# A change to a kernel

A Trainium2 kernel in Tile for eight cores. Each change is traced through the code before it is run; then its result is given, and at the end why.

## The inputs

From the reference program:

~~~python
D_MODEL = 1024
BATCH = 1
SEQ = 1024
DEPTH = 1
BRANCH_WIDTH = D_MODEL // 2
HEAD_DIM = 64
N_BRANCH = 4
CONV_WIDTH_A = BRANCH_WIDTH
CONV_K = 3
NSA_HEADS = BRANCH_WIDTH // HEAD_DIM
NSA_KV_GROUPS = 2
NSA_REP = NSA_HEADS // NSA_KV_GROUPS
NSA_WIDTH = NSA_HEADS * HEAD_DIM
KV_WIDTH = NSA_KV_GROUPS * HEAD_DIM
CMP_BLOCK = 32
CMP_STRIDE = 16
SLC_BLOCK = 64
SLC_TOPN = 16
WIN = 512
Q_BLOCK = 128
NEG = -1e30
FORCE = 1e6
POOL_WINDOWS = (2, 4, 8, 16)
POOL_GROUPS = len(POOL_WINDOWS)
POOL_GROUP_DIM = BRANCH_WIDTH // POOL_GROUPS
POOL_WIDTH = BRANCH_WIDTH
SGU_CHUNK = 128
SGU_GROUPS = 4
SGU_WIDTH = BRANCH_WIDTH
SGU_GROUP_DIM = SGU_WIDTH // SGU_GROUPS
D_FF = 2816
FF_CONV_K = 3
RMS_EPS = 1e-6
IN_SPLITS = (CONV_WIDTH_A, CONV_WIDTH_A, CONV_WIDTH_A, NSA_WIDTH, 6 * KV_WIDTH, 3 * NSA_HEADS,
             POOL_WIDTH, 2 * SGU_WIDTH, N_BRANCH * D_MODEL)
N_IN = sum(IN_SPLITS)
kernel_name = 'hybrid_gated_parallel_mixer'
_drawn_inputs = setup_float32
def setup_float32(seed: int = 0) -> dict:
    key = jax.random.key(0)
    k = jax.random.split(key, 20)
    f32 = jnp.float32
    nrm = lambda kk, shape: jax.random.normal(kk, shape, f32)
    L = DEPTH
    return {
        'x': nrm(k[0], (BATCH, SEQ, D_MODEL)),
        'norm1_g': 1.0 + 0.1 * nrm(k[1], (L, D_MODEL)),
        'w_in': nrm(k[2], (L, D_MODEL, N_IN)) * D_MODEL ** -0.5,
        'conv_a_w': nrm(k[3], (L, CONV_K, CONV_WIDTH_A)) * CONV_K ** -0.5,
        'qk_norm_g': 1.0 + 0.1 * nrm(k[4], (L, 4, HEAD_DIM)),
        'cmp_pe': 0.5 * nrm(k[5], (L, 2, CMP_BLOCK, HEAD_DIM)),
        'cmp_w1': nrm(k[6], (L, 2, CMP_BLOCK * HEAD_DIM, HEAD_DIM)) * (CMP_BLOCK * HEAD_DIM) ** -0.5,
        'cmp_w2': nrm(k[7], (L, 2, HEAD_DIM, HEAD_DIM)) * HEAD_DIM ** -0.5,
        'pool_w': nrm(k[8], (L, POOL_GROUPS, POOL_GROUP_DIM, POOL_GROUP_DIM)) * POOL_GROUP_DIM ** -0.5,
        'pool_scale': 1.0 + 0.1 * nrm(k[9], (L, POOL_WIDTH)),
        'sgu_norm_g': 1.0 + 0.1 * nrm(k[10], (L, SGU_WIDTH)),
        'sgu_w': nrm(k[11], (L, SGU_GROUPS, SGU_CHUNK, SGU_CHUNK)) * SGU_CHUNK ** -0.5,
        'sgu_b': 1.0 + 0.1 * nrm(k[12], (L, SGU_GROUPS, SGU_CHUNK)),
        'w_branch': nrm(k[13], (L, N_BRANCH, BRANCH_WIDTH, D_MODEL)) * BRANCH_WIDTH ** -0.5,
        'w_o': nrm(k[14], (L, D_MODEL, D_MODEL)) * D_MODEL ** -0.5,
        'norm2_g': 1.0 + 0.1 * nrm(k[15], (L, D_MODEL)),
        'w_up': nrm(k[16], (L, D_MODEL, 2 * D_FF)) * D_MODEL ** -0.5,
        'conv_ff_w': nrm(k[17], (L, FF_CONV_K, D_FF)) * FF_CONV_K ** -0.5,
        'w_down': nrm(k[18], (L, D_FF, D_MODEL)) * D_FF ** -0.5,
    }
def setup_float32(seed=0):
    import zlib
    import numpy as np
    out = dict(_drawn_inputs(seed))
    spreads = {}
    factors = {'qk_norm_g': 8.0, 'sgu_norm_g': 2.76}
    for name, (base, spread) in spreads.items():
        noise = np.random.default_rng([zlib.crc32(name.encode()), seed]).standard_normal(out[name].shape)
        drawn = base * np.exp(spread * noise) if base else spread * noise
        out[name] = __import__('jax').numpy.asarray(drawn.astype(out[name].dtype))
    for name, factor in factors.items():
        out[name] = (out[name] * factor).astype(out[name].dtype)
    return out
def setup_inputs():
    return {k: jnp.asarray(v).astype(jnp.bfloat16) for k, v in setup_float32(0).items()}
~~~

## The kernel

This version passes the check below. Parts that the changes do not touch are left out, as marked.

~~~python
import ml_dtypes
import numpy as np
from contextlib import ExitStack
from concourse import bass, mybir
from concourse.libnrt import PhysicalAddress, get_dma_mask_from_physical, logical_to_physical_core_id
F32 = mybir.dt.float32
BF = mybir.dt.bfloat16
ACT = mybir.ActivationFunctionType
OP = mybir.AluOpType
AX = mybir.AxisListType
GROUPS = [list(range(8))]
NEG = -1e30
# ... lines 13 to 15 left out
def _consts():
    p = np.arange(128)[:, None]
    f = np.arange(128)[None, :]
    ident = (p == f).astype(np.float32)
# ... lines 20 to 29 left out
    main = np.concatenate([mu, mut, me, met, tril, mc, mct], axis=1)
# ... lines 31 to 33 left out
    aux = np.zeros((8, 128, 28), np.float32)
# ... lines 35 to 41 left out
def kernel(tc, ins, outs):
    nc = tc.nc
    out = outs[0]
    V, S, PE, PL = nc.vector, nc.scalar, nc.tensor, nc.gpsimd
# ... lines 46 to 48 left out
    d_main = nc.inline_tensor(bf(main_np), name="c_main")
# ... lines 50 to 52 left out
    pid = nc.sync.partition_id()
# ... lines 54 to 60 left out
    def dma(o, i, eng=None, chain=0, after=None):
        ins_ = (eng or nc.sync).dma_start(out=o, in_=i)
        if after is not None:
            tc.add_manual_dep(ins_.ins, after.ins.name, dep, reason="behind the exchange")
        if chain:
            if len(wq) >= chain:
                tc.add_manual_dep(ins_.ins, wq[-chain].ins.name, dep, reason="throttle")
            wq.append(ins_)
        return ins_
    CH = 3
    with ExitStack() as es:
# ... lines 72 to 74 left out
        wk = p1.enter_context(tc.sbuf_pool(name="wk", bufs=1))
# ... lines 76 to 78 left out
        def mmt(nm="mm"):
            return pp.tile([128, 512], F32, name=nm, tag="mm", bufs=6)
        def tpt(nm="tp"):
            return pp.tile([128, 1024], BF, name=nm, tag="tp", bufs=1)
        xt = cst.tile([128, 1024], BF, name="xt")
        ident = cst.tile([128, 128], BF, name="ident")
        prg = cst.tile([8, 128], BF, name="prg")
        g1t = cst.tile([128, 8], F32, name="g1t")
# ... lines 87 to 89 left out
        prow = cst.tile([64, 128], BF, name="prow")
        V.memset(prow[:], 0.0)
        prf = cst.tile([128, 64], F32, name="prf")
# ... lines 93 to 98 left out
        PL.memset(mhalf[:], -0.5)
        def whalf(nm):
            return wp.tile([128, 2048], BF, name=nm, tag="W")
        def wcols(nm, c0, n, ch=CH, after=None):
            r = []
            for u in range(2):
                v_ = whalf("%s_%d" % (nm, u))[:, 0:4 * n].rearrange("p (k n) -> p k n", k=4)
                dma(v_, w_in[512 * u:512 * u + 512, bass.ds(c0, n) if not isinstance(c0, int) else slice(c0, c0 + n)].rearrange("(k p) n -> p k n", p=128), chain=ch, after=after)
                r += [v_[:, k, :] for k in range(4)]
            return r
        w_kva = wcols("w_kva", 2048, 512, 0)
        w_kvb = wcols("w_kvb", 2560, 280, 0)
        wac = cst.tile([128, 8, 5, 64], BF, name="wac")
        def load_wac(i, **kw):
            c0 = (512, 1024, 0, 2840)[i]
            dma(wac[:, :, i, :], w_in[:, bass.ds(pid * 64 + c0, 64)].rearrange("(k p) n -> p k n", p=128), **kw)
        load_wac(0)
        load_wac(1)
        cmain = cst.tile([128, 5 * 128 + 512 + 1024], BF, name="cmain")
        MU, MUT, ME, MET, TRIL = [cmain[:, i * 128:(i + 1) * 128] for i in range(5)]
        MC = cmain[:, 640:1152].rearrange("p (i n) -> p i n", i=8)
        MCT = cmain[:, 1152:2176]
        aux = cst.tile([128, 28], F32, name="aux")
        anyv = aux[:, 0:8]
        R1 = cst.tile([128, 8, 262], BF, name="R1")
        R2 = cst.tile([128, 8, 384], BF, name="R2")
        H = cst.tile([128, 8, 8, 128], BF, name="H")
        TG = cst.tile([128, 8, 4, 128], BF, name="TG")
        ACr = cst.tile([128, 8, 128], BF, name="ACr")
        OB = cst.tile([128, 8, 64], BF, name="OB")
        KC = cst.tile([128, 128], BF, name="KC")
# ... lines 130 to 136 stand in the diff
            inc = cc.remote_dma_broadcast_einops(dst, src, remote_sem=cc.sems[i], **kw)
            cc.wait_inc(cc.sems[i], inc, acquire=acq)
        A2A = dict(rearrange="R p S f -> S p R f")
        AG = dict(repeat="R p f -> S p R f")
        w1bd = wk.tile([128, 32, 128], BF, name="w1bd", tag="Pm0")
        V.memset(w1bd[0:64, :, 64:128], 0.0)
        PL.memset(w1bd[64:128, :, 0:64], 0.0)
        pe_n = cst.tile([32, 2, 64], BF, name="pe_n")
        w2t = cst.tile([128, 128], BF, name="w2t")
        V.memset(w2t[:], 0.0)
        order = [0, 2, 3, 1]
        ident2 = cst.tile([128, 128], BF, name="ident2")
        V.tensor_scalar(out=ident2[:], in0=ident[:], scalar1=2.0, scalar2=None, op0=OP.mult)
        tp = tpt()
        PE.transpose(tp[:, 0:8], prg[:], ident[0:8, 0:8])
        V.tensor_copy(g1t[:], tp[:, 0:8])
        g1 = g1t[:].unsqueeze(2)
        st = cst.tile([128, 2], F32, name="st")
        rst = cst.tile([128, 1], F32, name="rst")
        junk = wk.tile([128, 1024], BF, name="junk", tag="t2")
        S.activation(junk[:], xt[:], ACT.Square, accum_out=st[:, 0:1])
        V.tensor_scalar(out=st[:, 1:2], in0=st[:, 0:1], scalar1=1.0 / 1024, scalar2=1e-6, op0=OP.mult, op1=OP.add)
        r0pow = PL.tensor_tensor(out=rst[:], in0=st[:, 1:2], in1=mhalf[:, 0:1], op=OP.pow)
        hn = wk.tile([128, 1024], BF, name="hn", tag="t1")
# ... lines 161 to 177 stand in the diff
                            (20, ins["pool_scale"][0].rearrange("(k p) -> k p", p=128))):
                dma(prow[r0:r0 + src.shape[0], :], src, eng=nc.gpsimd)
            dma(prow[32:36, 0:64], ins["qk_norm_g"][0], eng=nc.gpsimd)
            for u in range(2):
                dma(prow[36:39, 64 * u:64 * u + 64], ins["conv_a_w"][0], eng=nc.gpsimd)
        kva, kvb = mmt("kva"), mmt("kvb")
        for k in range(8):
            PE.matmul(kva[:], hM[k], w_kva[k], start=k == 0, stop=k == 7)
        cvn = wk.tile([128, 2, 2, 64], BF, name="cvn")
        S.copy(cvn[:].rearrange("p g i d -> p i g d"), kva[:, 0:256].rearrange("p (i g d) -> p i g d", i=2, g=2))
        for k in range(8):
            PE.matmul(kvb[:, 0:280], hM[k], w_kvb[k], start=k == 0, stop=k == 7)
        B1 = wk.tile([128, 8, 262], BF, name="B1", tag="B1")
        B2 = wk.tile([64, 8, 384], BF, name="B2", tag="B2")
        with tc.issue_after(r0pow.ins):
            PL.memset(B1[:, :, 192:193], 1.0)
            PL.memset(B1[:, :, 257:258], 1.0)
            PL.memset(B1[:, :, 261:262], 0.0)
        tpc = pp.tile([128, 1024], BF, name="tpc", tag="o", bufs=1)
        for g in range(2):
            kv_end = PE.transpose(tpc[:, g * 128:(g + 1) * 128], cvn[:, g].rearrange("p i d -> p (i d)"), ident[:])
        V.tensor_copy(B1[:, 0:4, 0:128], tpc[:, 0:128].unsqueeze(1).to_broadcast([128, 4, 128]))
        V.tensor_copy(B1[:, 4:8, 0:128], tpc[:, 128:256].unsqueeze(1).to_broadcast([128, 4, 128]))
        for g in range(2):
            S.copy(B1[:, 4 * g:4 * g + 4, 128:192], kva[:, 384 + 64 * g:448 + 64 * g].unsqueeze(1).to_broadcast([128, 4, 64]))
        ge = wk.tile([128, 24], F32, name="ge")
        S.activation(ge[:], kvb[:, 256:280], ACT.Exp, scale=-1.0)
        V.tensor_scalar(out=ge[:], in0=ge[:], scalar1=1.0, scalar2=None, op0=OP.add)
        V.reciprocal(ge[:], ge[:])
        V.tensor_copy(B1[:, :, 258:261], ge[:].rearrange("p (h c) -> p h c", h=8))
        V.tensor_copy(B1[:, 0:4, 193:257], kvb[:, 128:192].unsqueeze(1).to_broadcast([128, 4, 64]))
# ... lines 209 to 215 stand in the diff
        dma(KC[64:67, :], d_kc[:, :])
# ... lines 217 to 222 stand in the diff
        S.activation(sq[:, 10:12, :], kvb[:, 0:128].rearrange("p (g d) -> p g d", g=2), ACT.Square)
        def rsq(a, b):
            V.tensor_reduce(out=rq[:, a:b], in_=sq[:, a:b, :], axis=AX.X, op=OP.add)
            V.tensor_scalar(out=rq[:, a:b], in0=rq[:, a:b], scalar1=1.0 / 64, scalar2=1e-6, op0=OP.mult, op1=OP.add)
            PL.tensor_tensor(out=rq[:, a:b], in0=rq[:, a:b], in1=mhalf[:, 0:b - a], op=OP.pow)
        qn = wk.tile([128, 8, 64], BF, name="qn")
        kn = wk.tile([128, 4, 64], BF, name="kn")
        rsq(8, 12)
        V.tensor_tensor(out=kn[:, 0:2, :], in0=kva[:, 256:384].rearrange("p (g d) -> p g d", g=2),
                        in1=rq[:, 8:10].unsqueeze(2).to_broadcast([128, 2, 64]), op=OP.mult)
        V.tensor_tensor(out=kn[:, 2:4, :], in0=kvb[:, 0:128].rearrange("p (g d) -> p g d", g=2),
# ... lines 234 to 248 stand in the diff
                            in1=rq[:, 0:8].unsqueeze(2).to_broadcast([128, 8, 64]), op=OP.mult)
            yield
            tpk = tpt("tpk")
            with tc.issue_after(q_last.ins):
                for i in range(4):
                    PE.transpose(tpk[0:64, i * 128:(i + 1) * 128], kn[:, i, :], ident[:])
            for i in range(4):
                ty, g = i // 2, i % 2
                o_, i_ = B2[:, 4 * g:4 * g + 4, 128 + 128 * ty:256 + 128 * ty], tpk[0:64, i * 128:(i + 1) * 128].unsqueeze(1).to_broadcast([64, 4, 128])
                V.tensor_scalar(out=o_, in0=i_, scalar1=prf[0:64, 34 + ty:35 + ty], scalar2=None, op0=OP.mult)
            yield
            yield
            tpq = pp.tile([128, 1024], BF, name="tpq", tag="o", bufs=1)
            for h in range(8):
                PE.transpose(tpq[0:64, h * 128:(h + 1) * 128], qn[:, h, :], ident[:])
            S.activation(B2[:, :, 0:128], tpq[0:64, :].rearrange("p (h s) -> p h s", h=8), ACT.Copy, scale=prf[0:64, 32:33])
            xchg(cc1, 1, R2[0:64], B2[:], [R2[0:64]], **A2A)
            yield
        ACs = wk.tile([128, 8, 128], BF, name="ACs")
        ub = wk.tile([128, 514], F32, name="ub")
# ... lines 269 to 285 stand in the diff
                if hb == 0:
                    S.copy(ub[hi, 0:2], ub[lo, 512:514])
                    S.copy(wac[:, :, 4, :], wac[:, :, 2, :])
            for hb in range(2):
                p_bp = mmt("pbp")
                me_, ot = (lo, hi) if hb == 0 else (hi, lo)
                for k in range(8):
                    PE.matmul(p_bp[:], wac[:, k, 2 + hb:4 + hb, :], H[:, 4 * hb:4 * hb + 4, k, :], start=k == 0, stop=k == 7)
                    if k % 4 == 3:
                        yield
                S.copy(pl[ot, 16:528], p_bp[ot])
                S.copy(ab[me_], p_bp[me_])
                if hb == 0:
                    S.copy(pl[lo, 0:16], pl[hi, 512:528])
        def mix(a_, b_, na=1, nb=1):
            for n_, _ in enumerate(a_):
# ... lines 302 to 323 stand in the diff
        dma(poolw[64:128], ins["pool_w"][0].rearrange("g (u c) d -> c (g u) d", u=2), after=a2a2)
        hid = wk.tile([128, 64], BF, name="hid")
        def cmp_head():
            S.copy(w1bd[0:64, :, 0:64], w1c[0:64])
            V.tensor_copy(w1bd[64:128, :, 64:128], w1c[64:128])
            peT = cst.tile([128, 32], BF, name="peT")
            tpp = tpt("tpp")
            with tc.issue_after(ac_last[0].ins):
                PE.transpose(tpp[:, 0:32], pe_n[:].rearrange("l j d -> l (j d)"), ident[0:32, 0:32])
            V.tensor_copy(peT[:], tpp[:, 0:32])
            yield
            pb = mmt("pb")
            for l in range(32):
                PE.matmul(pb[:, 0:1], w1bd[:, l, :], peT[:, l:l + 1], start=l == 0, stop=l == 31)
            peb = cst.tile([128, 2], F32, name="peb")
            V.tensor_copy(peb[:, 0:1], pb[:, 0:1])
            V.tensor_scalar(out=peb[:, 1:2], in0=pb[:, 0:1], scalar1=0.5, scalar2=None, op0=OP.mult)
            yield
            CT = wk.tile([128, 1024], BF, name="CT", tag="t1")
            V.tensor_copy(CT[:].rearrange("p (r s) -> p r s", r=8), R1[:, :, 0:128])
            yield
            hc = mmt("hc")
            for l in range(32):
                PE.matmul(hc[:, 0:63], w1bd[:, l, :], CT[:, l:l + 16 * 62 + 1:16], start=l == 0, stop=l == 31)
            ct = wk.tile([128, 64], F32, name="ct")
            th = wk.tile([128, 64], F32, name="th")
            S.activation(th[:, 0:63], hc[:, 0:63], ACT.Tanh, scale=0.5, bias=peb[:, 1:2])
            V.tensor_scalar(out=ct[:, 0:63], in0=hc[:, 0:63], scalar1=peb[:, 0:1], scalar2=0.5, op0=OP.add, op1=OP.mult)
            V.scalar_tensor_tensor(out=hid[:, 0:63], in0=th[:, 0:63], scalar=1.0, in1=ct[:, 0:63], op0=OP.add, op1=OP.mult)
            yield
            yield
# ... lines 355 to 361 left out
        def cmp_tail():
            kvc = mmt("kvc")
            PE.matmul(kvc[0:63, 0:128], hid[:, 0:63], w2t[:], start=True, stop=True)
            V.tensor_copy(VC[0:63, 0:64], kvc[0:63, 64:128])
            S.activation(kcs[0:63, :], kvc[0:63, 0:64], ACT.Square, accum_out=rk[0:63, 0:1])
            V.tensor_scalar(out=rk[0:63, 1:2], in0=rk[0:63, 0:1], scalar1=1.0 / 64, scalar2=1e-6, op0=OP.mult, op1=OP.add)
            PL.tensor_tensor(out=rk[0:63, 0:1], in0=rk[0:63, 1:2], in1=mhalf[0:63, 0:1], op=OP.pow)
            V.tensor_scalar(out=kcn[0:63, :], in0=kvc[0:63, 0:64], scalar1=rk[0:63, 0:1], scalar2=None, op0=OP.mult)
            yield
            yield
            tpkc = tpt("tpkc")
            PE.transpose(tpkc[0:64, 0:63], kcn[0:63, :], ident[0:63, 0:63])
            V.tensor_scalar(out=KC[0:64, 0:63], in0=tpkc[0:64, 0:63], scalar1=prf[0:64, 33:34], scalar2=None, op0=OP.mult)
            yield
# ... lines 376 to 378 left out
        def smax_chunk(i, typ, j0, j1, dst):
            ps = mmt("smx")
# ... lines 381 to 393 left out
        def att_max(hb):
            pms[hb] = pm = wk2.tile([128, 4, 3, 2], F32, name="pm")
            NMXs[hb] = NMX = wk2.tile([128, 4, 67], BF, name="NMX")
            with tc.issue_after(r0pow.ins):
                PL.memset(NMX[:, :, 0:64], 0.0)
            for qi in range(4):
                i = 4 * hb + qi
                for typ in range(2):
                    lo = 0 if typ == 0 else max(0, i - 4)
                    if hb == 0:
                        smax_chunk(i, typ, lo, i + 1, pm[:, qi, typ, 0:1])
                    else:
                        mid = 4 if typ == 0 else lo + 3
                        smax_chunk(i, typ, lo, mid, pm[:, qi, typ, 0:1])
                        smax_chunk(i, typ, mid, i + 1, pm[:, qi, typ, 1:2])
                    yield
        def att_neg(hb):
            pm, NMX = pms[hb], NMXs[hb]
            nch = 1 + hb
            psc = mmt("psc")
            for qi in range(4):
                i = 4 * hb + qi
                PE.matmul(psc[:, qi * 64:(qi + 1) * 64], qT(i), KC[:, 0:64], start=True, stop=False)
                PE.matmul(psc[:, qi * 64:(qi + 1) * 64], ident[:], MC[:, i, :], start=False, stop=True)
            V.tensor_reduce(out=NMX[:, :, 66:67], in_=psc[:, 0:256].rearrange("p (q n) -> p q n", q=4),
                            axis=AX.X, op=OP.max, negate=True)
            V.tensor_reduce(out=NMX[:, :, 64:66], in_=pm[:, :, 0:2, 0:nch], axis=AX.X, op=OP.max, negate=True)
            yield
            pn = mmt("pn")
            for qi in range(4):
                PE.matmul(pn[0:67, qi * 128:(qi + 1) * 128], NMX[:, qi, :], ident[:], start=True, stop=True)
            V.tensor_copy(R2[64:67, 4 * hb:4 * hb + 4, 0:128], pn[64:67, :].rearrange("p (q s) -> p q s", q=4))
            yield
        Pms = [None, None]
        Pcs = [None, None]
        def att_exp(hb):
            Pms[hb] = Pm = wk.tile([128, 2, 4 * hb + 4, 512], BF, name="Pm%d" % hb, tag="Pm%d" % hb)
            Pcs[hb] = Pc = wk2.tile([128, 512], BF, name="Pc")
            for j in range(4 * hb + 4):
                for typ in range(2):
# ... lines 434 to 438 left out
                    ps = mmt("sT")
# ... lines 440 to 450 left out
            ps = mmt("sTc")
# ... lines 452 to 455 left out
        def att_pv(hb):
            Pm, Pc = Pms[hb], Pcs[hb]
            for qp in range(2):
                po = mmt("po")[:, 0:390].rearrange("p (u b d) -> p u b d", u=2, b=3)
                i0 = 4 * hb + 2 * qp
                for u in range(2):
                    i = i0 + u
                    qs = slice((2 * qp + u) * 128, (2 * qp + u + 1) * 128)
                    for typ in range(2):
                        lo = 0 if typ == 0 else max(0, i - 4)
# ... lines 466 to 482 left out
        brT = [None] * 4
        def br_d():
# ... lines 485 to 488 left out
            V.tensor_tensor(out=WT[:], in0=tpw[:, 0:512].rearrange("p (g t) -> p g t", g=4),
                            in1=TRIL.unsqueeze(1).to_broadcast([128, 4, 128]), op=OP.mult)
            psv, psu = mmt("psv"), mmt("psu")
            for k in range(8):
                PE.matmul(psv[:], hM[k], wsv[k], start=k == 0, stop=k == 7)
                if k % 4 == 3:
                    yield
            for c in range(4):
                for k in range(8):
                    PE.matmul(psu[:, c * 128:(c + 1) * 128], wsu[k][:, c * 128:(c + 1) * 128], hM[k], start=k == 0, stop=k == 7)
                yield
            vg = wk.tile([128, 512], F32, name="vg")
            S.activation(vg[:], psv[:], ACT.Gelu)
            uT = wk.tile([128, 4, 128], BF, name="uT")
            S.activation(uT[:].rearrange("p c s -> p (c s)"), psu[:], ACT.Gelu)
            ms = cst.tile([128, 4], F32, name="ms")
            vsq = wk.tile([128, 512], BF, name="vsq")
            S.activation(vsq[:], vg[:], ACT.Square, accum_out=ms[:, 0:1])
            V.tensor_scalar(out=ms[:, 1:2], in0=ms[:, 0:1], scalar1=1.0 / 512, scalar2=1e-6, op0=OP.mult, op1=OP.add)
            PL.tensor_tensor(out=ms[:, 2:3], in0=ms[:, 1:2], in1=mhalf[:, 0:1], op=OP.pow)
            vb = wk.tile([128, 512], BF, name="vb")
            V.tensor_scalar(out=vb[:], in0=vg[:], scalar1=ms[:, 2:3], scalar2=None, op0=OP.mult)
            yield
            yield
            ps = mmt("pmix")
            for g in range(4):
                PE.matmul(ps[:, g * 128:(g + 1) * 128], vb[:, g * 128:(g + 1) * 128], WT[:, g, :], start=True, stop=True)
            mx = wk.tile([128, 4, 128], F32, name="mx")
            for g in range(4):
                V.scalar_tensor_tensor(out=mx[:, g, :], in0=ps[:, g * 128:(g + 1) * 128], scalar=prf[:, 16 + g:17 + g],
                                       in1=bB[:, g, :], op0=OP.mult, op1=OP.add)
            odT = cst.tile([128, 4, 128], BF, name="odT")
# ... lines 521 to 562 stand in the diff
                V.tensor_copy(oaT[64 * u:64 * u + 64], ACr[0:64, u:8:2, :])
            brT[0] = oaT
            ps = mmt("pc")
            for r in range(8):
                PE.matmul(ps[:, (r // 2) * 128:(r // 2 + 1) * 128], poolw[64:128, r, :], ACr[64:128, r, :],
                          start=r % 2 == 0, stop=r % 2 == 1)
            ocT = cst.tile([128, 4, 128], BF, name="ocT")
            V.tensor_tensor(out=ocT[:], in0=ps[:].rearrange("p (g s) -> p g s", g=4),
                            in1=prf[:, 20:24].unsqueeze(2).to_broadcast([128, 4, 128]), op=OP.mult)
            brT[2] = ocT
            yield
        M = cst.tile([128, 8, 128], F32, name="M")
# ... lines 575 to 580 stand in the diff
                v_ = whalf("wb%d%d" % (br, u))[:].rearrange("p (k n) -> p k n", k=2)
                dma(v_, ins["w_branch"][0, br, 256 * u:256 * u + 256, :].rearrange("(k p) n -> p k n", p=128), chain=CH)
                r += [v_[:, 0, :], v_[:, 1, :]]
            wbs[br] = r
        def merge(n_):
            br = order[n_]
            wb = wbs[br]
            for dh in range(2):
                pb_ = mmt("pbr")
# ... lines 590 to 596 stand in the diff
                ms_ = M[:, 4 * dh:4 * dh + 4, :]
                if n_ == 0:
                    V.scalar_tensor_tensor(out=ms_, in0=g_, scalar=1.0, in1=p4, op0=OP.add, op1=OP.mult)
                else:
                    tm = tms[:, dh]
                    V.scalar_tensor_tensor(out=tm, in0=g_, scalar=1.0, in1=p4, op0=OP.add, op1=OP.mult)
                    dst = Mb[:, 4 * dh:4 * dh + 4, :] if n_ == 3 else ms_
                    (V if n_ == 3 else PL).tensor_add(dst, ms_, tm)
        for br in order:
            load_wb(br)
        wo = []
        for hf in range(2):
            r = []
            for u in range(2):
                v_ = whalf("wo%d%d" % (hf, u))[:].rearrange("p (k n) -> p k n", k=4)
# ... lines 612 to 637 stand in the diff
        mix(pv_, fill, 4)
        xchg(cc1, 6, OB[:], OS[:], [OB[:]], **A2A)
        for _ in fill:
            pass
        obT = cst.tile([128, 4, 128], BF, name="obT")
        tpo = tpt("tpo")
        for c in range(4):
            PE.transpose(tpo[:, c * 128:(c + 1) * 128], OB[:, 2 * c:2 * c + 2, :].rearrange("p h d -> p (h d)"), ident[:])
        V.tensor_copy(obT[:].rearrange("p c s -> p (c s)"), tpo[:, 0:512])
        brT[1] = obT
# ... lines 648 to 650 left out
        for i in range(2):
            dma(wu[:, :, i, :], w_up[:, bass.ds(pid * 352 + 2816 * i, 352)].rearrange("(k p) n -> p k n", p=128), chain=CH)
        Hf = H[:].rearrange("p r k s -> p (r k s)")
        H2 = [Hf[:, 4096 * i:4096 * i + 4096].rearrange("p (r k s) -> p r k s", r=8, k=4) for i in range(2)]
        FO = [Hf[:, 4096 * i:4096 * i + 4096].rearrange("p (r f) -> p r f", r=8) for i in range(2)]
        for _ in merge(3):
            pass
        x2 = wf.tile([128, 1024], F32, name="x2")
        jk2 = wf.tile([128, 1024], BF, name="jk2")
        s2 = cst.tile([128, 8], F32, name="s2")
# ... lines 661 to 680 stand in the diff
                else:
# ... lines 682 to 689 stand in the diff
            S.activation(jk2[:, cs], x2[:, cs], ACT.Square, accum_out=s2[:, hf:hf + 1])
        h2_sent = mark()
        V.tensor_add(s2[:, 2:3], s2[:, 0:1], s2[:, 1:2])
        V.tensor_scalar(out=s2[:, 3:4], in0=s2[:, 2:3], scalar1=1.0 / 1024, scalar2=1e-6, op0=OP.mult, op1=OP.add)
        PL.tensor_tensor(out=s2[:, 4:5], in0=s2[:, 3:4], in1=mhalf[:, 0:1], op=OP.pow)
        rhl = cst.tile([128, 2], BF, name="rhl")
        V.tensor_copy(rhl[:, 0:1], s2[:, 4:5])
        V.tensor_sub(rhl[:, 1:2], s2[:, 4:5], rhl[:, 0:1])
        pr = mmt("pr")
        PE.matmul(pr[0:2, 0:128], rhl[:], ident[:], start=True, stop=True)
        rr = cst.tile([2, 128], BF, name="rr")
        V.tensor_copy(rr[:], pr[0:2, 0:128])
        xchg(cc1, 9, RX, rr[:], [RX], **AG)
# ... lines 703 to 708 left out
        for a, (m0, mn) in enumerate(MT):
            dma(cfw[0:mn, a, :], ins["conv_ff_w"][0, :, m0:m0 + mn].rearrange("j p -> p j"), after=h2_sent)
# ... lines 711 to 713 left out
        for a, (m0, mn) in enumerate(MT):
            r = []
            for i in range(4):
                v_ = whalf("wd%d%d" % (a, i))[:].rearrange("p (r n) -> p r n", r=2)
                dma(v_[0:mn], wd_r[m0:m0 + mn, 2 * i:2 * i + 2, :], chain=CH, after=h2_sent)
# ... lines 719 to 734 left out
        def up_tail(a, hb):
            m0, mn = MT[a]
            pg, pu = banks[a, hb]
            if hb == 0:
                gss[a] = wf.tile([128, 1026], F32, name="gs", bufs=2)
                ATs[a] = wf.tile([128, 8, 128], BF, name="AT", bufs=2)
                V.memset(gss[a][:, 0:2], 0.0)
            gs, AT = gss[a], ATs[a]
            c0 = 512 * hb
# ... lines 744 to 763 left out
        for hb in range(2):
# ... lines 765 to 767 left out
        for hb in range(2):
# ... lines 769 to 772 left out
        def to_rank0(i, c0, n, src):
            fo = FO[c0 // 512][:, :, c0 % 512:c0 % 512 + n]
            for arm in tc.SwitchCoreId([mybir.EngineType.Pool, mybir.EngineType.SP], n=128):
# ... lines 776 to 779 left out
                if r:
                    cc1.remote_dma(fo[:, r, :], src, remote_sem=cc1.sems[i], pid=root.pnc, routing_id=root.rid,
                                   dma_engine_mask=mask(r))
                else:
                    cc1.wait_inc(cc1.sems[i], sum(bin(mask(c)).count("1") for c in range(1, 8)), acquire=[fo])
# ... lines 785 to 788 left out
        def down(i, a):
            c0, n = pieces[i]
            mn = MT[a][1]
            ps = dn[i][:, 0:n]
# ... lines 793 to 803 left out
~~~

## The check

Each version is built for the chip and then run in the instruction-level simulator with its race detector on. The run must end, and the outputs must be finite and agree with the reference within bounds. A version can fail by a data race, a semaphore race, a deadlock, NaN or inf, wrong values, a read of memory that it has not written, or a refusal by the build. The simulator fills memory that was never written with NaN and refuses most reads of bytes that still belong to an earlier tile. Tile gives a tile its slot at its first write; tiles of one tag take their slots in the order in which the code first writes them, while other ready work may be reordered; a deadlock over slots is found when the kernel is built.

## Change 1, to the kernel above

~~~diff
--- before.py
+++ after.py
@@ -130,7 +130,7 @@
         RX = R1[0:2, :, 0:128]
         ARs = [R2[:, :, 128 * a:128 * a + 128] for a in range(3)]
         cc1 = es.enter_context(tc.collective(
-            replica_groups=GROUPS, shared_outs=[R1[:], R2[:], H[:], TG[:], ACr[:], OB[:]], sems=16))
+            replica_groups=GROUPS, shared_outs=[R1[:], R2[:], H[:], TG[:], ACr[:], OB[:]], sems=17))
         V.memset(R2[64:128, :, :], 0.0)
         V.memset(KC[:], 0.0)
         def xchg(cc, i, dst, src, acq, **kw):
@@ -161,17 +161,21 @@
         V.tensor_scalar(out=hn[:], in0=xt[:], scalar1=rst[:], scalar2=None, op0=OP.mult)
         hT = cst.tile([128, 8, 128], BF, name="hT")
         tph = pp.tile([128, 1024], BF, name="tph", tag="o", bufs=1)
+        tph2 = tpt("tph2")
         for k in range(8):
-            PE.transpose(tph[:, k * 128:(k + 1) * 128], hn[:, k * 128:(k + 1) * 128], ident[:])
-        for u in range(2):
-            V.tensor_tensor(out=hT[:, 4 * u:4 * u + 4], in0=tph[:, 512 * u:512 * u + 512].rearrange("p (k s) -> p k s", k=4),
-                            in1=g1[:, 4 * u:4 * u + 4].to_broadcast([128, 4, 128]), op=OP.mult)
-        xchg(cc1, 2, H[:].rearrange("p r k s -> p r (k s)"), hT[:].rearrange("p k s -> p (k s)"), [H[:]], **AG)
+            PE.transpose((tph if k < 4 else tph2)[:, k % 4 * 128:(k % 4 + 1) * 128], hn[:, k * 128:(k + 1) * 128], ident[:])
+        V.tensor_tensor(out=hT[:, 0:4], in0=tph[:, 0:512].rearrange("p (k s) -> p k s", k=4),
+                        in1=g1[:, 0:4].to_broadcast([128, 4, 128]), op=OP.mult)
+        for k in range(4, 8):
+            S.activation(hT[:, k, :], tph2[:, (k - 4) * 128:(k - 3) * 128], ACT.Copy, scale=g1t[:, k:k + 1])
+        for u, sem in ((0, 2), (1, 16)):
+            xchg(cc1, sem, H[:, :, 4 * u:4 * u + 4, :].rearrange("p r k s -> p r (k s)"),
+                 hT[:, 4 * u:4 * u + 4].rearrange("p k s -> p (k s)"), [H[:, :, 4 * u:4 * u + 4, :]], **AG)
         hsent = mark()
         hM = [hT[:, k, :] for k in range(8)]
-        w_q = wcols("w_q", 1536, 512, 0, after=hsent)
         load_wac(2, after=hsent)
         load_wac(3, after=hsent)
+        wm = wcols("wm", pid * 512 + 4376, 512, 0, after=hsent)
         with tc.issue_after(r0pow.ins):
             for r0, src in ((8, ins["norm2_g"][0].rearrange("(k p) -> k p", p=128)),
                             (16, ins["sgu_norm_g"][0].rearrange("(k p) -> k p", p=128)),
@@ -209,7 +213,7 @@
         S.copy(B1[:, 4:8, 193:257], kvb[:, 192:256].unsqueeze(1).to_broadcast([128, 4, 64]))
         xchg(cc1, 0, R1[:], B1[:], [R1[:]], **A2A)
         a2a1 = mark()
-        wm = wcols("wm", pid * 512 + 4376, 512, after=a2a1)
+        w_q = wcols("w_q", 1536, 512, 0, after=a2a1)
         dma(cmain[:, 0:640], d_main[:, 0:640], after=a2a1)
         dma(aux[:], d_aux[bass.ds(pid * 128, 128), :], after=a2a1)
         dma(R2[64:67, :, :], d_krows[:, :].rearrange("a (r f) -> a r f", r=8), after=a2a1)
@@ -217,6 +221,11 @@
         dma(pe_n[:], ins["cmp_pe"][0].rearrange("j l d -> l j d"))
         for j in range(2):
             dma(w2t[64 * j:64 * j + 64, 64 * j:64 * j + 64], ins["cmp_w2"][0, j])
+        w1c = whalf("w1c")[:].rearrange("p (l f) -> p l f", l=32)
+        for j in range(2):
+            dma(w1c[64 * j:64 * j + 64], ins["cmp_w1"][0, j].rearrange("(l d) f -> d l f", d=64), chain=CH)
+        dma(cmain[:, 640:2176], d_main[:, 640:2176], chain=CH)
+        wsv = wcols("wsv", 3864, 512)
         sq = wk.tile([128, 12, 64], F32, name="sq")
         rq = cst.tile([128, 12], F32, name="rq")
         S.activation(sq[:, 8:10, :], kva[:, 256:384].rearrange("p (g d) -> p g d", g=2), ACT.Square)
@@ -234,15 +243,9 @@
                         in1=rq[:, 10:12].unsqueeze(2).to_broadcast([128, 2, 64]), op=OP.mult)
         def q_part():
             qps = mmt("qps")
-            with tc.issue_after(ac_last[0].ins):
+            with tc.issue_after(gate_last[0].ins):
                 for k in range(8):
                     q_last = PE.matmul(qps[:], hM[k], w_q[k], start=k == 0, stop=k == 7)
-            tp = tpt("tppr")
-            with tc.issue_after(q_last.ins):
-                PE.transpose(tp[:, 0:64], prow[:], ident[0:64, 0:64])
-            V.tensor_copy(prf[:], tp[:, 0:64])
-            V.tensor_scalar(out=prf[0:64, 32:33], in0=prf[0:64, 32:33], scalar1=0.125, scalar2=None, op0=OP.mult)
-            V.tensor_scalar(out=prf[:, 8:16], in0=prf[:, 8:16], scalar1=0.5, scalar2=None, op0=OP.mult)
             S.activation(sq[:, 0:8, :], qps[:].rearrange("p (h d) -> p h d", h=8), ACT.Square)
             rsq(0, 8)
             V.tensor_tensor(out=qn[:], in0=qps[:].rearrange("p (h d) -> p h d", h=8),
@@ -269,17 +272,19 @@
         pl = wk.tile([128, 528], F32, name="pl")
         ab = wk.tile([128, 512], F32, name="ab")
         lo, hi = slice(0, 64), slice(64, 128)
-        ac_last = [None]
+        ac_last, gate_last = [None], [None]
         def br_ac():
             V.memset(ub[0:64, 0:2], 0.0)
             V.memset(pl[64:128, 0:16], 0.0)
+            pca = [mmt("pca") for _ in range(2)]
+            for kh in range(2):
+                for hb in range(2):
+                    for k in range(4 * kh, 4 * kh + 4):
+                        ac_last[0] = PE.matmul(pca[hb][:], wac[:, k, 0:2, :], H[:, 4 * hb:4 * hb + 4, k, :], start=k == 0, stop=k == 7)
+                    yield
             for hb in range(2):
-                p_ca = mmt("pca")
+                p_ca = pca[hb]
                 me_, ot = (lo, hi) if hb == 0 else (hi, lo)
-                for k in range(8):
-                    ac_last[0] = PE.matmul(p_ca[:], wac[:, k, 0:2, :], H[:, 4 * hb:4 * hb + 4, k, :], start=k == 0, stop=k == 7)
-                    if k % 4 == 3:
-                        yield
                 ac = wk.tile([128, 512], F32, name="ac")
                 S.copy(ac[me_], p_ca[ot])
                 V.tensor_tensor(out=ub[me_, 2:514], in0=p_ca[me_], in1=ac[me_], op=OP.mult)
@@ -302,22 +307,72 @@
                 if n_ % na == na - 1:
                     for _i in range(nb):
                         next(b_, None)
-        ac_ = br_ac()
-        next(ac_)
-        next(ac_)
+        def br_ac_vec():
+            t1 = wk.tile([128, 528], F32, name="t1", tag="t1")
+            t2 = wk.tile([128, 528], F32, name="t2", tag="t2")
+            PL.tensor_add(t1[:, 1:528], pl[:, 1:528], pl[:, 0:527])
+            y = wk.tile([128, 512], F32, name="ya")
+            S.activation(y[:], ub[:, 0:512], ACT.Copy, scale=prf[:, 36:37])
+            V.scalar_tensor_tensor(out=y[:], in0=ub[:, 1:513], scalar=prf[:, 37:38], in1=y[:], op0=OP.mult, op1=OP.add)
+            V.scalar_tensor_tensor(out=y[:], in0=ub[:, 2:514], scalar=prf[:, 38:39], in1=y[:], op0=OP.mult, op1=OP.add)
+            yield
+            for u, r_ in ((0, lo), (1, hi)):
+                V.tensor_tensor(out=ACs[0:64, 4 * u:4 * u + 4, :].rearrange("p r s -> p (r s)"), in0=ab[r_], in1=y[r_], op=OP.mult)
+            for a_, b_, s_, c_ in ((t2, t1, 2, 8), (t1, t2, 4, 9), (t2, t1, 8, 10)):
+                n0 = 2 * s_ - 1
+                V.scalar_tensor_tensor(out=a_[:, n0:528], in0=b_[:, n0 - s_:528 - s_], scalar=aux[:, c_:c_ + 1],
+                                       in1=b_[:, n0:528], op0=OP.mult, op1=OP.add)
+            yield
+            sc_ = wk.tile([128, 16], F32, name="sc_")
+            V.tensor_tensor(out=sc_[hi], in0=t2[hi, 16:32], in1=aux[hi, 12:28], op=OP.mult)
+            for u, r_ in ((0, hi), (1, lo)):
+                V.scalar_tensor_tensor(out=ACs[hi, 4 * u:4 * u + 4, :].rearrange("p r s -> p (r s)"), in0=t2[r_, 16:528],
+                                       scalar=aux[r_, 11:12], in1=pl[r_, 16:528], op0=OP.mult, op1=OP.subtract)
+            V.tensor_tensor(out=ACs[hi, 0, 0:16], in0=sc_[hi], in1=pl[hi, 16:32], op=OP.subtract)
+            xchg(cc1, 3, ACr[:], ACs[:], [ACr[:]], **A2A)
+            yield
+        def gates(i):
+            TS = wk.tile([128, 8, 2, 128], BF, name="TS%d" % i, tag="B%d" % (i + 1))
+            for b in range(2):
+                for hb in range(2):
+                    ps = mmt("pg")
+                    for k in range(8):
+                        gate_last[0] = PE.matmul(ps[:], wm[k][:, (2 * i + b) * 128:(2 * i + b + 1) * 128], H[:, 4 * hb:4 * hb + 4, k, :], start=k == 0, stop=k == 7)
+                        if k % 4 == 3:
+                            yield
+                    S.activation(TS[:, 4 * hb:4 * hb + 4, b, :], ps[:].rearrange("p (r s) -> p r s", r=4), ACT.Tanh, scale=0.5)
+            xchg(cc1, 4 + i, TG[:, :, 2 * i:2 * i + 2, :].rearrange("p r b s -> p r (b s)"), TS[:].rearrange("p r b s -> p r (b s)"), [TG[:]], **A2A)
+            yield
+        def chain_(*gs):
+            for g in gs:
+                yield from g
+        def alt(a_, b_):
+            gs = [a_, b_]
+            while gs:
+                for g in list(gs):
+                    try:
+                        yield next(g)
+                    except StopIteration:
+                        gs.remove(g)
+        for _ in br_ac():
+            pass
+        tp = tpt("tppr")
+        with tc.issue_after(ac_last[0].ins):
+            PE.transpose(tp[:, 0:64], prow[:], ident[0:64, 0:64])
+        V.tensor_copy(prf[:], tp[:, 0:64])
+        V.tensor_scalar(out=prf[0:64, 32:33], in0=prf[0:64, 32:33], scalar1=0.125, scalar2=None, op0=OP.mult)
+        V.tensor_scalar(out=prf[:, 8:16], in0=prf[:, 8:16], scalar1=0.5, scalar2=None, op0=OP.mult)
+        for _ in br_ac_vec():
+            pass
+        g_ = chain_(gates(0), gates(1))
+        for _ in range(4):
+            next(g_)
         q_ = q_part()
-        mix(ac_, q_)
-        for _ in q_:
-            pass
+        mix(q_, g_)
         a2a2 = mark()
-        w1c = whalf("w1c")[:].rearrange("p (l f) -> p l f", l=32)
-        for j in range(2):
-            dma(w1c[64 * j:64 * j + 64], ins["cmp_w1"][0, j].rearrange("(l d) f -> d l f", d=64), chain=CH, after=a2a2)
-        dma(cmain[:, 640:2176], d_main[:, 640:2176], chain=CH, after=a2a2)
         poolw = cst.tile([128, 8, 128], BF, name="poolw")
         swn = cst.tile([128, 4, 128], BF, name="swn")
         bB = cst.tile([128, 4, 128], BF, name="bB")
-        wsv = wcols("wsv", 3864, 512, after=a2a2)
         wsu = wcols("wsu", 3352, 512, after=a2a2)
         dma(swn[:], ins["sgu_w"][0].rearrange("g t s -> t g s"), after=a2a2)
         dma(bB[:].rearrange("p g t -> p (g t)"), ins["sgu_b"][0].rearrange("g t -> (g t)").unsqueeze(0).to_broadcast([128, 512]), after=a2a2)
@@ -521,42 +576,6 @@
             V.tensor_mul(odT[:], mx[:], uT[:])
             brT[3] = odT
             yield
-        def br_ac_vec():
-            t1 = wk.tile([128, 528], F32, name="t1", tag="t1")
-            t2 = wk.tile([128, 528], F32, name="t2", tag="t2")
-            PL.tensor_add(t1[:, 1:528], pl[:, 1:528], pl[:, 0:527])
-            y = wk.tile([128, 512], F32, name="ya")
-            S.activation(y[:], ub[:, 0:512], ACT.Copy, scale=prf[:, 36:37])
-            V.scalar_tensor_tensor(out=y[:], in0=ub[:, 1:513], scalar=prf[:, 37:38], in1=y[:], op0=OP.mult, op1=OP.add)
-            V.scalar_tensor_tensor(out=y[:], in0=ub[:, 2:514], scalar=prf[:, 38:39], in1=y[:], op0=OP.mult, op1=OP.add)
-            yield
-            for u, r_ in ((0, lo), (1, hi)):
-                V.tensor_tensor(out=ACs[0:64, 4 * u:4 * u + 4, :].rearrange("p r s -> p (r s)"), in0=ab[r_], in1=y[r_], op=OP.mult)
-            for a_, b_, s_, c_ in ((t2, t1, 2, 8), (t1, t2, 4, 9), (t2, t1, 8, 10)):
-                n0 = 2 * s_ - 1
-                V.scalar_tensor_tensor(out=a_[:, n0:528], in0=b_[:, n0 - s_:528 - s_], scalar=aux[:, c_:c_ + 1],
-                                       in1=b_[:, n0:528], op0=OP.mult, op1=OP.add)
-            yield
-            sc_ = wk.tile([128, 16], F32, name="sc_")
-            V.tensor_tensor(out=sc_[hi], in0=t2[hi, 16:32], in1=aux[hi, 12:28], op=OP.mult)
-            for u, r_ in ((0, hi), (1, lo)):
-                V.scalar_tensor_tensor(out=ACs[hi, 4 * u:4 * u + 4, :].rearrange("p r s -> p (r s)"), in0=t2[r_, 16:528],
-                                       scalar=aux[r_, 11:12], in1=pl[r_, 16:528], op0=OP.mult, op1=OP.subtract)
-            V.tensor_tensor(out=ACs[hi, 0, 0:16], in0=sc_[hi], in1=pl[hi, 16:32], op=OP.subtract)
-            xchg(cc1, 3, ACr[:], ACs[:], [ACr[:]], **A2A)
-            yield
-        def gates(i):
-            TS = wk.tile([128, 8, 2, 128], BF, name="TS%d" % i, tag="B%d" % (i + 1))
-            for b in range(2):
-                for hb in range(2):
-                    ps = mmt("pg")
-                    for k in range(8):
-                        PE.matmul(ps[:], wm[k][:, (2 * i + b) * 128:(2 * i + b + 1) * 128], H[:, 4 * hb:4 * hb + 4, k, :], start=k == 0, stop=k == 7)
-                        if k % 4 == 3:
-                            yield
-                    S.activation(TS[:, 4 * hb:4 * hb + 4, b, :], ps[:].rearrange("p (r s) -> p r s", r=4), ACT.Tanh, scale=0.5)
-            xchg(cc1, 4 + i, TG[:, :, 2 * i:2 * i + 2, :].rearrange("p r b s -> p r (b s)"), TS[:].rearrange("p r b s -> p r (b s)"), [TG[:]], **A2A)
-            yield
         def post_ac():
             oaT = cst.tile([128, 4, 128], BF, name="oaT")
             for u in range(2):
@@ -575,6 +594,7 @@
         Mb = cst.tile([128, 8, 128], BF, name="Mb")
         tms = cst.tile([128, 2, 4, 128], F32, name="tms")
         wbs = {}
+        m3 = [None]
         def load_wb(br):
             r = []
             for u in range(2):
@@ -590,7 +610,7 @@
                 for dt_ in range(4):
                     for k in range(4):
                         c0 = (4 * dh + dt_) * 128
-                        PE.matmul(pb_[:, dt_ * 128:(dt_ + 1) * 128], wb[k][:, c0:c0 + 128], brT[br][:, k, :], start=k == 0, stop=k == 3)
+                        m3[0] = PE.matmul(pb_[:, dt_ * 128:(dt_ + 1) * 128], wb[k][:, c0:c0 + 128], brT[br][:, k, :], start=k == 0, stop=k == 3)
                 yield
                 g_ = TG[:, 2 * br + dh, :, :]
                 p4 = pb_[:].rearrange("p (d s) -> p d s", d=4)
@@ -612,26 +632,9 @@
                 dma(v_, ins["w_o"][0, 512 * u:512 * u + 512, 512 * hf:512 * hf + 512].rearrange("(k p) n -> p k n", p=128), chain=CH)
                 r += [v_[:, k, :] for k in range(4)]
             wo.append(r)
-        def chain_(*gs):
-            for g in gs:
-                yield from g
-        def run(main, fill, every):
-            n = 0
-            for _ in main:
-                n += 1
-                if n % every == 0:
-                    next(fill, None)
-        for _ in br_ac_vec():
-            pass
-        cmp_ = chain_(cmp_head(), cmp_tail())
-        g_ = chain_(gates(0), gates(1))
-        d_ = br_d()
-        for _ in range(2):
-            next(g_)
-        mix(att_max(0), g_)
-        mix(cmp_, g_)
-        mix(chain_(att_max(1), att_neg(0), att_neg(1)), d_)
-        fill = chain_(d_, g_, post_ac(), merge(0), merge(1), merge(2))
+        mix(alt(att_max(0), chain_(cmp_head(), cmp_tail())), g_, 2)
+        fill = chain_(g_, br_d(), post_ac(), merge(0), merge(1), merge(2))
+        mix(chain_(att_max(1), att_neg(0), att_neg(1)), fill)
         mix(att_exp(0), fill, 4)
         pv_ = chain_(att_pv(0), att_pv(1))
         mix(att_exp(1), pv_, 3)
@@ -661,20 +664,24 @@
         x2T = wf.tile([128, 8, 128], BF, name="x2T")
         ones2 = cst.tile([2, 128], BF, name="ones2")
         V.memset(ones2[:], 1.0)
+        t_last = [None]
         rows = [mmt("pwo%d" % hf) for hf in range(2)]
-        def row_mm(k0):
-            for hf in range(2):
+        def row_mm(hfs, k0):
+            for hf in hfs:
                 for k in range(k0, k0 + 4):
-                    PE.matmul(rows[hf][:], Mb[:, k, :], wo[hf][k], start=k == 0, stop=k == 7)
-        row_mm(0)
+                    t_last[0] = PE.matmul(rows[hf][:], Mb[:, k, :], wo[hf][k], start=k == 0, stop=k == 7)
+        with tc.issue_after(m3[0].ins):
+            row_mm((0,), 0)
         for hf in range(2):
-            pT = mmt("pT")
+            pTs = [mmt("pT") for _ in range(2)]
             for dt_ in range(4):
                 d0 = dt_ * 128
-                o_ = pT[:, d0:d0 + 128]
-                PE.matmul(o_, xt[:, 512 * hf + d0:512 * hf + d0 + 128], ident2[:], start=True, stop=False)
-                for k in range(8):
-                    t_last = PE.matmul(o_, wo[hf][k][:, d0:d0 + 128], Mb[:, k, :], start=False, stop=k == 7)
+                o_ = pTs[dt_ % 2][:, dt_ // 2 * 128:dt_ // 2 * 128 + 128]
+                with tc.issue_after(t_last[0].ins):
+                    PE.matmul(o_, xt[:, 512 * hf + d0:512 * hf + d0 + 128], ident2[:], start=True, stop=False)
+                    for k in range(8):
+                        t_ = PE.matmul(o_, wo[hf][k][:, d0:d0 + 128], Mb[:, k, :], start=False, stop=k == 7)
+                t_last[0] = t_
                 d_i = 4 * hf + dt_
                 if dt_ % 2:
                     S.activation(x2T[:, d_i, :], o_, ACT.Copy, scale=prf[:, 8 + d_i:9 + d_i])
@@ -682,8 +689,10 @@
                     V.tensor_scalar(out=x2T[:, d_i, :], in0=o_, scalar1=prf[:, 8 + d_i:9 + d_i], scalar2=None, op0=OP.mult)
             xchg(cc1, 7 + hf, H2[hf].rearrange("p r k s -> p r (k s)"),
                  x2T[:, 4 * hf:4 * hf + 4, :].rearrange("p k s -> p (k s)"), [H2[hf]], **AG)
-        with tc.issue_after(t_last.ins):
-            row_mm(4)
+        with tc.issue_after(t_last[0].ins):
+            row_mm((0,), 4)
+            row_mm((1,), 0)
+            row_mm((1,), 4)
         for hf in range(2):
             cs = slice(hf * 512, (hf + 1) * 512)
             V.scalar_tensor_tensor(out=x2[:, cs], in0=rows[hf][:], scalar=0.5, in1=xt[:, cs], op0=OP.mult, op1=OP.add)
~~~

### Trace

1. Hunks in diff order.
 - `sems=16` becomes 17.
 - The `hn` transposes split into `tph` (tag "o") and `tph2` (tag "tp"). ScalarE writes `hT[:, 4:8]`. The H exchange becomes two halves on semaphores 2 and 16.
 - `wm` loads before `w_q`. `w1c`, `cmain[:, 640:2176]` and `wsv` load earlier.
 - `q_part` follows `gate_last` and loses the `prf` block.
 - `br_ac` opens two `pca` banks, with k halves outermost.
 - `br_ac_vec`, `gates` and `chain_` move up; `alt` is new; the `prf` block moves to kernel scope.
 - The driver is re-interleaved, `run` goes, and `m3` is added.
 - The w_o part uses two `pT` banks per half, and `row_mm` takes a list of halves.

2. Semaphore 16. With 17 semaphores the indices are 0 to 16. The old 16 allowed 0 to 15, so no passing use can already hold 16. The two H exchanges therefore never share a count.

3. H halves. `H[:, :, 4u:4u+4, :]` is [128, 8, 4, 128]; k and s are adjacent, so "(k s)" gives f = 512. The source is `hT[:, 4u:4u+4]` as [128, 512], which fits "R p f -> S p R f". The destination's r stride of 1024 exceeds 512, which is legal in the same way as the strided RX. Is each half awaited before it is read? The acquire names exactly that half. `br_ac` with kh=0 reads k 0..3 and with kh=1 reads k 4..7; gates read both. Both exchanges are emitted before all these reads.

4. `tph2`. For k=4..7, `k % 4 * 128` gives columns 0..511, and the activation reads (k-4)*128, so they match. Tag "tp" has one slot; the earlier `tp` is finished by `V.tensor_copy(g1t[:], ...)`. The scale `g1t[:, k:k+1]` is an F32 [128,1] pointer, and that tile is already written. V reads the "o" bank and S the "tp" bank, so no bank is shared. All eight hT blocks are covered once.

5. W slots. First-write order is now kva, kvb, wm, w_q, w1c, wsv, wsu, wb, wo, wd. The pool's depth is not printed. Can a load wait on a release that itself needs a later load? kva and kvb are released by matmuls needing only hM. wm needs H, and its exchanges need no later W tile. w_q follows `gate_last`, which uses wm, loaded before it. w1c feeds `cmp_head`, whose `pe_n` and `w2t` loads precede it. wsv and wsu feed `br_d`, while `swn` and `bB` are not W tiles and are queued ahead of the wb loads. So likely no cycle appears at a depth that holds several of these users together.

6. The throttle. `chain=CH` makes a load follow the one three earlier in `wq`. wm now uses chain 0, so the list starts with w1c, w1c, cmain, wsv, wsv. All edges point backwards.

7. `prf` and `aux` before `br_ac_vec`. The moved block writes `prf` from `prow`, whose loads are emitted after `hsent`. It runs before `br_ac_vec` reads columns 36 to 38, and before `q_part` reads columns 32, 34 and 35. `aux` is loaded after a2a1, ahead in the code. `ac_last[0]` is set because `br_ac` was drained first.

8. `br_ac` by hand. kh=0: bank 0 takes k 0..3 with start at k=0, then bank 1 the same. kh=1 adds k 4..7 to each, with stop at 7. The two open groups sit in different banks, so neither start clears the other's bits. kva, kvb and two pca use four of the six "mm" slots. The reads of kva and kvb need no later PE result, so pbp and pg get slots.

9. Gates against q. Four `next(g_)` calls end at the second k=7 yield (b=0, hb=1). TS0's first write came after the second yield, into tag B1, and waits only for exchange 0 to finish reading B1. `gate_last` is set when `q_part` starts. The shown `q_part` yields four times, bringing g_ to step 8 of 18. TS1 shares tag B2 with B2. B2's first write is in `q_part`, and TS1's is in `gates(1)`, beyond step 9. The tag order is B2 then TS1, and TS1 waits for exchange 1's read of B2. Nothing before that send needs TS1.

10. Tags t1 and t2. The order is hn, t1, CT and junk, t2. CT comes in `cmp_head`, after `br_ac_vec` is drained. t1 at 2112 bytes is unchanged.

11. Driver. `alt` catches StopIteration from `next(g)` and drops that generator. att_max(0) yields 8 times and cmp about ten (some lines are left out). g_ gets about nine steps, and whatever remains leads `fill`. `fill` runs br_d, post_ac and the merges in order, so brT[0], [2], [3] and TG are emitted before merge(0..2). KC columns are written by `cmp_tail` inside that mix, before att_neg. Could psv and psu, held over br_d's yields, starve the smx tiles? Two held banks leave four, and each smx is consumed by a reduction that needs no later matmul; slots come from a free pool.

12. Exchange order. Sends go 2, 16, 0, 3, 1, 4, 5 on every core. Can a core overwrite H through exchange 7 while another still reads it? The sender's merges read TG, which needs every core's gates sends, and those follow that core's H reads by gates. Its merge also reads ACr, sent after that core's `br_ac`.

13. w_o part. `m3[0]` is set by merge(3). rows[0] opens with k 0..3. pTs[0] takes dt 0 and 2 at columns 0 and 128, and pTs[1] takes dt 1 and 3. Does the start for dt 2 spoil dt 0? dt 0 has already stopped, and first_mm clears bits rather than data, as the Trainium skill's PSUM page states. V reads pTs[0] and S reads pTs[1]. PE's write of dt 2 meets V's read of dt 0 in one bank, but Tile serialises a same-bank pair within a tensor.

14. Slots there: rows[0], four pT and rows[1] make six. rows[0] completes with k 4..7, and rows[1] runs 0..3 then 4..7 with start only at 0. `t_last[0]` is always set before an `issue_after` reads it, and its edges point backwards on PE.

15. Removed names. `run` has no printed use, and the printed users of `t_last` were all rewritten; the left-out lines cannot be judged. `tp` at kernel scope is rebound only after its old readers.

16. Weighing. No fault was met. The riskiest new access is the read of H by halves, closed by `[H[:, :, 4 * u:4 * u + 4, :]]` with its own semaphore; next is TS1's reuse of B2's slot, closed by the first-write order. The W pool's depth remains unseen. The forecast is that the version passes.

Verdict before the run: it passes the check (chance of passing: 83 in 100).

### Result

The version passed the check.

## Why change 1 passed

A near version read memory that it had not written, or went out of bounds:

~~~text
concourse.bass_interp.WorkerFailure: Worker process crashed during simulation: 1 (exit code 1), 2 (exit code 1), 3 (exit code 1), 4 (exit code 1), 5 (exit code 1), 6 (exit code 1), 8 (exit code 1)
Worker 1 raised RuntimeError: Attempt to read data for sbuf tensor prf_120 (id: 11) accessed memory that's uninitialized
(The other workers' errors are in this exception's `raised`, and on stderr.)
~~~

From that version to this one:

~~~diff
--- before.py
+++ after.py
@@ -247,10 +247,4 @@
                 for k in range(8):
                     q_last = PE.matmul(qps[:], hM[k], w_q[k], start=k == 0, stop=k == 7)
-            tp = tpt("tppr")
-            with tc.issue_after(q_last.ins):
-                PE.transpose(tp[:, 0:64], prow[:], ident[0:64, 0:64])
-            V.tensor_copy(prf[:], tp[:, 0:64])
-            V.tensor_scalar(out=prf[0:64, 32:33], in0=prf[0:64, 32:33], scalar1=0.125, scalar2=None, op0=OP.mult)
-            V.tensor_scalar(out=prf[:, 8:16], in0=prf[:, 8:16], scalar1=0.5, scalar2=None, op0=OP.mult)
             S.activation(sq[:, 0:8, :], qps[:].rearrange("p (h d) -> p h d", h=8), ACT.Square)
             rsq(0, 8)
@@ -363,4 +357,10 @@
         for _ in br_ac():
             pass
+        tp = tpt("tppr")
+        with tc.issue_after(ac_last[0].ins):
+            PE.transpose(tp[:, 0:64], prow[:], ident[0:64, 0:64])
+        V.tensor_copy(prf[:], tp[:, 0:64])
+        V.tensor_scalar(out=prf[0:64, 32:33], in0=prf[0:64, 32:33], scalar1=0.125, scalar2=None, op0=OP.mult)
+        V.tensor_scalar(out=prf[:, 8:16], in0=prf[:, 8:16], scalar1=0.5, scalar2=None, op0=OP.mult)
         for _ in br_ac_vec():
             pass
~~~

The weakest place was `prf`. `br_ac_vec` reads `prf[:, 36:37]`, `prf[:, 37:38]` and `prf[:, 38:39]`, and the loop that drains it now runs before `q_ = q_part()`. In the near version `V.tensor_copy(prf[:], tp[:, 0:64])` still stood inside `q_part`, so the code traced these reads before any write of `prf`. A dependency that Tile draws for a read can only reach a write already traced, so nothing made the reads wait.

The near run ended with "Attempt to read data for sbuf tensor prf_120 (id: 11) accessed memory that's uninitialized". The message names the tensor but not the reader; likely it is `S.activation(y[:], ub[:, 0:512], ACT.Copy, scale=prf[:, 36:37])`, the first to be traced.

This version moves the transpose, the copy and both scalings between the loop over `br_ac()` and the loop over `br_ac_vec()`. In the kernel before the change, `for _ in q_:` had drained `q_part` before `br_ac_vec` was called.

The rule comes from the code's tracing order and the message: a tile that ScalarE or VectorE reads, as `prf` is read here, needs a write earlier in the trace than its first read. What a chip would read there was not tried.

The trace in hindsight. No step that bears on `prf` is false. Two slips change nothing: step 5 gives the `w2t` load to `cmp_head`, but `cmp_tail` reads `w2t`, and step 12 has the merge read `ACr`, which `post_ac` reads to fill `brT`. Step 7 decided it: "It runs before `br_ac_vec` reads columns 36 to 38, and before `q_part` reads columns 32, 34 and 35". The code bears out those columns. Step 16 ranked the H halves and TS1 as riskiest and left out `prf`, the place where the near version broke. Recounted: `q_part` yields 4 times, each `gates` 9, so step 8 of 18 holds. Step 11's "about ten" rested partly on left-out lines: the printed ones give 8 yields for `cmp_head` and `cmp_tail` together. The pass settles the unseen W pool depth of steps 5 and 16 and the left-out users in step 15.

To carry over. When generators are reordered, list the tiles that each one reads but another fills, and check that the filling write is traced before the generator that reads it is drained.
